# A change to a kernel

A Trainium2 kernel in raw Bass for eight cores. Each change is traced through the code before it is run; then its result is given, and at the end why.

## The inputs

From the reference program:

~~~python
D_MODEL = 1024
BATCH = 8
SEQ = 2048
DEPTH = 2
HEAD_DIM = 64
CONV_CH = D_MODEL // 4
LRU_WIDTH = D_MODEL // 4
LRU_HEADS = LRU_WIDTH // HEAD_DIM
ATT_WIDTH = D_MODEL // 2
ATT_HEADS = ATT_WIDTH // HEAD_DIM
D_MIX = CONV_CH + LRU_WIDTH + ATT_WIDTH
D_IN_PROJ = 2 * CONV_CH + 2 * LRU_WIDTH + 3 * ATT_WIDTH
IN_SPLITS = (CONV_CH, 2 * CONV_CH, 2 * CONV_CH + LRU_WIDTH, 2 * CONV_CH + 2 * LRU_WIDTH,
             2 * CONV_CH + 2 * LRU_WIDTH + ATT_WIDTH, 2 * CONV_CH + 2 * LRU_WIDTH + 2 * ATT_WIDTH)
CONV_KERNEL = 31
LRU_CONV_KERNEL = 4
LRU_C = 8.0
DILATED_PATTERNS = ((128, 1), (512, 4), (2048, 16))
ROPE_THETA = 10000.0
N_MEM = 256
MEM_HEADS = 4
MEM_HEAD_DIM = D_MODEL // MEM_HEADS
D_FF = 2816
FFN_CONV_KERNEL = 3
EPS = 1e-6
def setup_inputs(seed: int = 0) -> dict:
    key = jax.random.key(seed)
    ks = iter(jax.random.split(key, 40))
    L = DEPTH
    f32 = jnp.float32
    def nrm(shape, fan_in):
        return jax.random.normal(next(ks), shape, f32) * (fan_in ** -0.5)
    def gain(shape):
        return 1.0 + 0.05 * jax.random.normal(next(ks), shape, f32)
    def bias(shape):
        return 0.02 * jax.random.normal(next(ks), shape, f32)
    x = jax.random.normal(next(ks), (BATCH, SEQ, D_MODEL), f32)
    mem = jax.random.normal(next(ks), (BATCH, N_MEM, D_MODEL), f32)
    u = jax.random.uniform(next(ks), (L, LRU_WIDTH), f32, 0.9, 0.999)
    a0 = u ** (1.0 / LRU_C)
    lru_lambda = jnp.log(a0) - jnp.log1p(-a0)
    blk = LRU_WIDTH // LRU_HEADS
    return {
        "x": x,
        "mem": mem,
        "g_mix_pre": gain((L, D_MODEL)),
        "w_in": nrm((L, D_MODEL, D_IN_PROJ), D_MODEL),
        "conv_w": nrm((L, CONV_KERNEL, CONV_CH), CONV_KERNEL),
        "conv_b": bias((L, CONV_CH)),
        "conv_ln_g": gain((L, CONV_CH)),
        "conv_ln_b": bias((L, CONV_CH)),
        "lru_conv_w": nrm((L, LRU_CONV_KERNEL, LRU_WIDTH), LRU_CONV_KERNEL),
        "lru_conv_b": bias((L, LRU_WIDTH)),
        "lru_w_a": nrm((L, LRU_HEADS, blk, blk), blk),
        "lru_b_a": bias((L, LRU_WIDTH)),
        "lru_w_i": nrm((L, LRU_HEADS, blk, blk), blk),
        "lru_b_i": bias((L, LRU_WIDTH)),
        "lru_lambda": lru_lambda,
        "w_out": nrm((L, D_MIX, D_MODEL), D_MIX),
        "g_mix_post": gain((L, D_MODEL)),
        "g_mem_pre": gain((L, D_MODEL)),
        "g_mem_kv": gain((L, D_MODEL)),
        "w_mem_q": nrm((L, D_MODEL, D_MODEL), D_MODEL),
        "w_mem_kv": nrm((L, D_MODEL, 2 * D_MODEL), D_MODEL),
        "w_mem_o": nrm((L, D_MODEL, D_MODEL), D_MODEL),
        "g_mem_post": gain((L, D_MODEL)),
        "g_ffn_pre": gain((L, D_MODEL)),
        "w_up": nrm((L, D_MODEL, 2 * D_FF), D_MODEL),
        "ffn_conv_w": nrm((L, FFN_CONV_KERNEL, 2 * D_FF), FFN_CONV_KERNEL),
        "ffn_conv_b": bias((L, 2 * D_FF)),
        "w_down": nrm((L, D_FF, D_MODEL), D_FF),
        "g_ffn_post": gain((L, D_MODEL)),
    }
~~~

## The kernel

This version passes the check below. Parts that the changes do not touch are left out, as marked.

~~~python
import contextlib
import numpy as np
import concourse.bass as bass
import concourse.mybir as mybir
from concourse.bass_utils import run_bass_kernel_spmd
F32 = mybir.dt.float32
BF16 = mybir.dt.bfloat16
AF = mybir.ActivationFunctionType
ALU = mybir.AluOpType
S = 2048
D = 1024
NL = 2
TB = 512
NTB = 4
NMEM = 256
DFF = 2816
NGC = 22
HT = 1024
# ... lines 19 to 24 left out
               ("conv_ln_b", 2), ("lru_conv_w", 8), ("lru_conv_b", 2), ("lru_b_a", 2), ("lru_b_i", 2),
               ("lru_lambda", 2), ("ffn_conv_w", 132), ("ffn_conv_b", 44)]:
    PC[_n] = _o
    _o += _w
NPAR = -(-_o // 8) * 8
W_IN_EXT = 2560
SEMAPHORES = ["setup_sp", "setup_pool", "masks", "xin0", "xin1", "xin2", "xin3", "xin4", "sqv", "xst0", "xst1", "xre0", "xre1", "consts", "full", "sq", "rs", "h", "x",
# ... lines 32 to 38 stand in the diff
    return slice(h * HT, (h + 1) * HT)
class Book:
    def __init__(self, handles, past):
        self.handles, self.past = handles, past
        self.count = {s: 0 for s in handles}
        self.spot = {}
        self.seen = {}
        self.bank_of, self.in_bank, self.next_bank, self.held = {}, {}, 0, {}
        self.rings, self.slot_of = {}, {}
    def hit(self, sem, *events, by=1):
        self.count[sem] += by
        for e in events:
            self.spot[e] = (sem, self.count[sem])
        return self.handles[sem], by
    def due(self, engine, *events):
        args = []
        for e in events:
            if self.past is None:
                continue
            sem, value = self.past.spot[e]
            if self.seen.get((engine, sem), 0) < value:
                self.seen[(engine, sem)] = value
                args.append((self.handles[sem], value))
        return args
    def open_tile(self, tile, banks=1, hold=False, at=None):
        b = self.next_bank if at is None else at
        while at is None and b % banks or any(b + i in self.held for i in range(banks)):
            b = (b + 1) % 8
        self.next_bank = (b + banks) % 8
        emptied = []
        for i in range(b, b + banks):
            if i in self.in_bank and ("emptied", self.in_bank[i]) not in emptied:
                emptied.append(("emptied", self.in_bank[i]))
            self.in_bank[i] = tile
            if hold:
                self.held[i] = tile
        self.bank_of[tile] = b
        return b, emptied
    def close_tile(self, tile):
        self.held = {b: t for b, t in self.held.items() if t != tile}
    def bank(self, tile):
        return self.bank_of[tile] if self.past is None else self.past.bank_of[tile]
# ... lines 81 to 88 left out
class Weave:
    def __init__(self):
        self.sides = []
    def add(self, side, delay=0, every=1):
        one = [side, delay, every]
        self.sides.append(one)
        return one
# ... lines 96 to 98 left out
    def tick(self):
        for one in list(self.sides):
            if one[1] > 0:
                one[1] -= 1
            else:
                one[1] = one[2] - 1
                self.step(one)
    def finish(self, *some):
        for one in (some or list(self.sides)):
            while one in self.sides:
                self.step(one)
class Weights:
    def __init__(self):
        self.order = []
        for l in range(NL):
# ... lines 114 to 120 stand in the diff
        self.asked = 0
    def slot(self, w):
        return self.index[w] % 4
def program(nc, bk, wts, dr, sb, psum):
    ps = [psum[:, b * TB:(b + 1) * TB] for b in range(8)]
    XH, HH, PAR, MSK, MEAN, IDENT, CST = (sb[n] for n in ("XH", "HH", "PAR", "MSK", "MEAN", "IDENT", "CST"))
    SQY, SQX, RS, WS = (sb[n] for n in ("SQY", "SQX", "RS", "WS"))
# ... lines 128 to 131 left out
    MT, MN, KM, VM, AM, BM, PM, DN, WK, WQ, WO = (sb[n] for n in ("MT", "MN", "KM", "VM", "AM", "BM", "PM", "DN", "WK", "WQ", "WO"))
# ... lines 133 to 142 left out
    def mixed(kc):
        return CA[:, kc, :] if kc < 2 else (BG[:, kc - 2, :] if kc < 4 else QT[:, kc - 4, :])
    def yt(h, c):
        return YFH[h][:, c, :] if c < 4 else YFX[0][:, c - 4, :]
    def pe_stat_y(pe, nm):
        tile = ("norm", nm)
        b, emptied = bk.open_tile(tile, 2, hold=True)
        for c in range(8):
            for w in bk.due("pe", ("consts",), ("sq", nm, c), *(emptied if c == 0 else [])):
                pe.wait_ge(*w)
            for tq in range(2):
                mm = pe.matmul(ps[b + tq], MEAN, SQY[:, bk.slot("sqy", (nm, c)), tbs(tq)], start=c == 0, stop=c == 7)
            mm.then_inc(*bk.hit("full", ("sq_used", nm, c), *([("full", tile)] if c == 7 else [])))
            yield
        bk.close_tile(tile)
    def pe_stat_x(pe, nm):
        tile = ("norm", nm)
        b, emptied = bk.open_tile(tile, 2, hold=True)
# ... lines 161 to 165 left out
                    *bk.hit("full", ("sq_used", nm, c, tq), *([("full", tile)] if c == 7 and tq == 1 else [])))
            yield
        bk.close_tile(tile)
    def act_root(act, nm, width=HT):
        tile = ("norm", nm)
        b = bk.bank(tile)
# ... lines 172 to 222 left out
    def dve_post(dve, nm, src):
# ... lines 224 to 231 left out
        for c in range(8):
# ... lines 233 to 236 left out
            dve.tensor_tensor(out=XH[h][:, c, :], in0=XH[h][:, c, :], in1=src(h, c), op=ALU.add).then_inc(
# ... lines 238 to 243 left out
        b, emptied = bk.open_tile(tile)
        s = wts.slot(w)
        for kc in range(8):
# ... lines 247 to 249 left out
        mm.then_inc(*bk.hit("full", ("full", tile), *([("w_used", w)] if used else [])))
    def pe_half(pe, tile, w, rhs, events):
        b, emptied = bk.open_tile(tile, 2)
# ... lines 253 to 258 left out
        mm.then_inc(*bk.hit("full", ("full", tile), ("w_used", w)))
# ... lines 260 to 266 left out
    def pool_feed(pool, last):
        while wts.asked <= min(last, len(wts.order) - 1):
            n = wts.asked
            w = wts.order[n]
            for x in bk.due("pool", *([("w_used", wts.order[n - 4])] if n >= 4 else [])):
                pool.wait_ge(*x)
            pool.dma_start(out=WS[:, n % 4, :, :], in_=w_source(w)).then_inc(*bk.hit("ws%d" % (n % 4), ("w", w), by=16))
            wts.asked += 1
# ... lines 275 to 279 left out
        for oc in range(8):
            pe_half(pe, ("y", l, kind, h, oc), (wname, l, h, oc), lambda kc, tq: src(kc)[:, tbs(2 * h + tq)], lambda kc: [])
            weave.tick()
    def act_y(act, l, kind, h, oc, dst, before):
# ... lines 284 to 288 left out
        act.activation(out=SQY[:, slot, :], in_=pair(bk.bank(tile)), func=AF.Square).then_inc(*bk.hit("sq", ("sq", nm, oc)))
        for w in bk.due("act", *before):
            act.wait_ge(*w)
        act.copy(out=dst(h, oc), in_=pair(bk.bank(tile))).then_inc(*bk.hit("y", tile, ("emptied", tile)))
    def act_proj_out(act, weave, l, kind, h, free):
        for oc in range(8):
# ... lines 295 to 326 left out
        b, emptied = bk.open_tile(tile)
        for kc in range(8):
# ... lines 329 to 331 left out
        mm.then_inc(*bk.hit("full", ("full", tile)))
    def act_project(act, weave, l, h):
# ... lines 334 to 337 left out
        for i in range(8):
# ... lines 339 to 344 left out
            act.copy(out=VS[:, blk % 2, :, :].rearrange("p a (c d) -> p a c d", c=3)[:, :, 0:3:2, :],
                     in_=ps[bk.bank(tile)].rearrange("p (a c d) -> p a c d", a=4, c=2)).then_inc(
                *bk.hit("vs", ("v_staged", l, blk), ("emptied", tile)))
            weave.tick()
        for ch in range(2):
            for tq in range(2):
# ... lines 351 to 355 left out
                act.activation(out=SGT[:, tq, :], in_=ps[bk.bank(tile)], func=AF.Sigmoid).then_inc(
# ... lines 357 to 359 left out
    def act_b(act, l, h, ch):
        for tq in range(2):
# ... lines 362 to 365 left out
            act.copy(out=BX[:, ch, 4 + tb * TB:4 + (tb + 1) * TB], in_=ps[bk.bank(tile)]).then_inc(
                *bk.hit("bx", ("bx", l, ch, tb), ("emptied", tile)))
        for tq in range(2):
# ... lines 369 to 372 left out
            act.activation(out=BG[:, ch, tbs(tb)], in_=ps[bk.bank(tile)], func=AF.Gelu_apprx_tanh).then_inc(
# ... lines 374 to 421 left out
    def dve_rope(dve, l, h, g, tq, qk):
        tb = 2 * h + tq
        n, slot = rotation(h, g, tq, qk)
        for i, (ab, cs) in enumerate(((0, 0), (1, 1), (0, 1), (1, 0))):
# ... lines 426 to 428 left out
            dve.tensor_tensor(out=RT[:, i, :], in0=ps[bk.bank(tile)], in1=CSN[:, tq, cs, :], op=ALU.mult).then_inc(
                *bk.hit("rope", ("rope", l, h, n, i), *([("emptied", tile)] if i >= 2 else [])))
        for ab in range(2):
# ... lines 432 to 434 left out
            dve.tensor_tensor(out=STG[h][:, slot, ab, :], in0=RT[:, 2 * ab, :], in1=RT[:, 2 * ab + 1, :],
                              op=(ALU.subtract, ALU.add)[ab]).then_inc(*bk.hit("rot", ("rot", l, h, n, ab)))
    def pool_project(pool, l):
# ... lines 438 to 441 left out
        pool.dma_start(out=WV.rearrange("p k (a c) -> p k a c", a=4), in_=dr["w_in"][l, 16:20].rearrange("a p k c -> p k a c")).then_inc(
            *bk.hit("wv", ("wv", l), by=16))
        pool.dma_start(out=IDENT, in_=dr["ident"][:, 0:128]).then_inc(*bk.hit("setup_pool", ("ident", l), by=16))
        pool.dma_start(out=EYE, in_=dr["ident"][:, 128:160]).then_inc(*bk.hit("setup_pool", ("ident", l), by=16))
        for a in range(4):
            pool.dma_start(out=GW[:, a, :], in_=dr["gw"][l, a]).then_inc(*bk.hit("gw", ("gw", l), by=16))
# ... lines 448 to 451 left out
        pool.dma_start(out=MSK.rearrange("p a t -> p (a t)"), in_=dr["msk"]).then_inc(*bk.hit("masks", ("masks", l), by=16))
        pool_feed(pool, wts.index[("in", l, 1, 1)] + 4)
        pool_mix(pool, l)
    def sp_project(sp, l, h):
        for tq in range(2):
# ... lines 457 to 463 left out
            for i, name in enumerate(("cos", "sin")):
                sp.dma_start(out=CSN[:, tq, i, :], in_=dr[name][:, tbs(tb)]).then_inc(*bk.hit("csn%d" % tq, ("csn", l, tb), by=16))
        if l == 0 and h == 0:
            for w in bk.due("sp", ("w", ("in", 0, 0, 8))):
                sp.wait_ge(*w)
            for c in range(8):
                sp.dma_start(out=XH[1][:, c, :], in_=dr["xT"][c * 128:(c + 1) * 128, hts(1)]).then_inc(
# ... lines 471 to 474 left out
        for i, (g, tq) in enumerate(GROUPS):
            for qk in range(2):
# ... lines 477 to 479 left out
                for hd in range(4):
                    for ab in range(2):
                        at = 64 * (hd % 2) + 32 * ab
                        sp.dma_start(out=(QT, KT)[qk][at:at + 32, 2 * g + hd // 2, tbs(2 * h + tq)],
                                     in_=STG[h][32 * hd:32 * hd + 32, slot, ab, :]).then_inc(*bk.hit("mv%d" % slot, ("moved", l, h, n), by=16))
# ... lines 485 to 489 left out
                sp.dma_start(out=dr["vd"][:, 128 * blk:128 * blk + 128, :].rearrange("a t c -> t a c"), in_=VS[:, blk % 2, :, :]).then_inc(
                    *bk.hit("vd%d" % (blk % 2), ("v_out", l, blk), by=16))
    def sp_store_x(sp, l, h, c):
        for w in bk.due("sp", ("x", (l - 1, "ffn_post", h), c)):
            sp.wait_ge(*w)
        sp.dma_start(out=dr["xd"][h, c], in_=XH[h][:, c, :]).then_inc(*bk.hit("xst%d" % h, ("x_stored", l, h), by=16))
# ... lines 496 to 534 left out
        b, emptied = bk.open_tile(tile, 2, at=2 * (t % 2))
# ... lines 536 to 548 left out
        mm.then_inc(*bk.hit("full", ("full", tile)))
# ... lines 550 to 578 left out
        mm.then_inc(*bk.hit("full", ("pv_done", l, u), *([("full", tile)] if t in LAST else []),
                            *([("v_used", l, p, pat)] if m == 3 and i == 1 else [])))
# ... lines 581 to 609 left out
            mm.then_inc(*bk.hit("full", ("full", tile)))
    def pe_ln(pe, l, tb, kind):
        tile = (kind, l, tb)
        b, emptied = bk.open_tile(tile, at=7)
# ... lines 614 to 617 left out
        mm.then_inc(*bk.hit("full", ("full", tile)))
# ... lines 619 to 624 left out
        b, emptied = bk.open_tile(tile, at=6)
        for w in bk.due("pe", *emptied, ("gw", l), ("ub", l, it)):
            pe.wait_ge(*w)
        pe.matmul(ps[6], GW[:, 2 * a + ch, :], UB[:, tbs(tq)], start=True, stop=True).then_inc(*bk.hit("full", ("full", tile)))
# ... lines 629 to 753 left out
    def dve_mix(dve, l):
        dve_lambda(dve, l)
        for t in range(NU + 5):
# ... lines 757 to 764 left out
            if t - 4 in LAST:
# ... lines 766 to 771 left out
                ins.then_inc(*bk.hit("attn", ("attn", l, p, m)))
# ... lines 773 to 777 left out
        for at, name in ((8, "lru_b_a"), (10, "lru_b_i"), (12, "conv_ln_g"), (14, "conv_ln_b")):
# ... lines 779 to 781 left out
    def dve_beside(dve, l, t):
        for tb in range(NTB):
            k = t - PERIOD * tb
            if k == 19:
                for ch in range(2):
                    for w in bk.due("dve", ("full", ("mean", l, tb)), ("conv", l, ch, tb), ("mean_in", l, ch, tb)):
                        dve.wait_ge(*w)
                    dve.scalar_tensor_tensor(out=AC[tb % 2][:, ch, :], in0=ps[7], scalar=-D / 256.0, in1=AC[tb % 2][:, ch, :], op0=ALU.mult,
                                             op1=ALU.add).then_inc(*bk.hit("ln", ("centred", l, ch, tb), *([("emptied", ("mean", l, tb))] if ch else [])))
# ... lines 791 to 796 left out
            if k == 27:
                for ch in range(2):
                    for w in bk.due("dve", ("silu", l, ch, tb), ("scaled", l, ch, tb)):
                        dve.wait_ge(*w)
                    dve.tensor_scalar(out=AC[tb % 2][:, ch, :], in0=AC[tb % 2][:, ch, :], scalar1=par(l, "conv_ln_g", ch),
                                      scalar2=par(l, "conv_ln_b", ch), op0=ALU.mult, op1=ALU.add).then_inc(*bk.hit("ln", ("z", l, ch, tb)))
# ... lines 803 to 813 left out
    def dve_tap(dve, l, it, j):
        ch, hf = it_at(it)
        src = BX[:, ch, 1 + j + HT * hf:1 + j + HT * hf + HT]
        if j == 0:
            for w in bk.due("dve", ("bpad", l), *[("bx", l, ch, tb) for tb in range(2 * hf + 2)], *([("ub", l, it - 1), ("iu", l, it - 1)] if it else [*stored(l, 1), *moved(l, 1)])):
                dve.wait_ge(*w)
            dve.tensor_scalar(out=U, in0=src, scalar1=par(l, "lru_conv_w", 4 * ch), scalar2=par(l, "lru_conv_b", ch),
                              op0=ALU.mult, op1=ALU.add).then_inc(*bk.hit("u", ("u", l, it, 0)))
        else:
            for w in bk.due("dve", ("u", l, it, j - 1)):
                dve.wait_ge(*w)
            dve.scalar_tensor_tensor(out=U, in0=src, scalar=par(l, "lru_conv_w", 4 * ch + j), in1=U, op0=ALU.mult, op1=ALU.add).then_inc(
                *bk.hit("u", ("u", l, it, j)))
    def dve_recur(dve, l, it, n):
# ... lines 828 to 832 left out
        elif n == 1:
# ... lines 834 to 838 left out
            dve.tensor_tensor_scan(out=T1, data0=T2, data1=T3, initial=CST[:, 16:17] if hf else 0.0, op0=ALU.mult, op1=ALU.add).then_inc(
# ... lines 840 to 846 left out
    def sp_mix(sp, l):
# ... lines 848 to 851 left out
        for h in range(2):
            for w in bk.due("sp", *done[h]):
                sp.wait_ge(*w)
            for c in range(8):
                sp.dma_start(out=XH[h][:, c, :], in_=dr["xd"][h, c] if l else dr["xT"][c * 128:(c + 1) * 128, hts(h)]).then_inc(
                    *bk.hit("xre%d" % h, ("x_back", l, h), by=16))
        for w in bk.due("sp", ("attn", l, 3, 3), ("cat", l, 1, 3)):
            sp.wait_ge(*w)
        for c in range(8):
            sp.dma_start(out=MT[:, c, :], in_=dr["memT"][c * 128:(c + 1) * 128, :]).then_inc(*bk.hit("memx", ("memx", l), by=16))
    def sp_taps(sp, l, n):
        tb, ch = n // 2, n % 2
        before = [("full", ("conv", l, ch_, tb_)) for tb_, ch_ in [((n - 3) // 2, (n - 3) % 2)] if n >= 3]
        for w in bk.due("sp", ("upad", l), *[("glu", l, ch, i) for i in range(tb + 1)], ("h", l, "mix_pre", 7, 1), *stored(l, 1), *before):
            sp.wait_ge(*w)
        for c in range(4):
            for i in range(4):
                at = 2 + i + TB * tb
                wd = TB + 28 - (i == 3)
                sp.dma_start(out=X4[32 * i:32 * i + 32, n % 3, c, 0:wd], in_=UPB[32 * c:32 * c + 32, ch, at:at + wd]).then_inc(
                    *bk.hit("xf%d" % (n % 3), ("x4", l, n), by=16))
    def sp_values(sp, l, n):
        p, pat = n // 3, (2, 0, 1)[n % 3]
        slot, prev = bk.take("vr", 5, (p, pat)) if l == 0 else (bk.slot("vr", (p, pat)), [((n - 5) // 3, (2, 0, 1)[(n - 5) % 3])] if n >= 5 else [])
        before = [("v_used", l, *key) for key in prev]
# ... lines 877 to 882 left out
        src = dr["vd"][p]
# ... lines 884 to 890 left out
        sp.dma_start(out=dst.rearrange("p (m r) c -> p m r c", m=4) if pat == 1 else dst, in_=src).then_inc(
            *bk.hit("vr%d" % slot, ("v_in", l, p, pat), by=16))
    def pe_kv_stat(pe, l):
        nm = (l, "kv", 0)
        b, emptied = bk.open_tile(("norm", nm), hold=True)
        for c in range(8):
            for w in bk.due("pe", ("sq", nm, c), *(emptied if c == 0 else [])):
                pe.wait_ge(*w)
            mm = pe.matmul(ps[b][:, 0:NMEM], MEAN, SQX[:, bk.slot("sqx", (nm, c)), 0:NMEM], start=c == 0, stop=c == 7)
            mm.then_inc(*bk.hit("full", ("sq_used", nm, c), *([("full", ("norm", nm))] if c == 7 else [])))
            if c % 2:
                if c == 7:
                    bk.close_tile(("norm", nm))
                yield
# ... lines 905 to 911 stand in the diff
        tile = (name, l, i)
        b, emptied = bk.open_tile(tile)
# ... lines 914 to 920 stand in the diff
    def pe_a(pe, l, hd, d):
        tile = ("am", l, hd, d)
        b, emptied = bk.open_tile(tile, 2)
        for dd in range(4):
            for j in (2 * hd, 2 * hd + 1):
                for w in bk.due("pe", *emptied, ("w", ("mq", l, j)), ("km", l, hd)):
                    pe.wait_ge(*w)
                mm = pe.matmul(ps[b + dd // 2][:, NMEM * (dd % 2):NMEM * (dd % 2) + NMEM], w_tile(("mq", l, j))[:, 4 * d + dd, :], KM[:, j, :],
                               start=j % 2 == 0, stop=j % 2 == 1)
        mm.then_inc(*bk.hit("full", ("full", tile), *([("w_used", ("mq", l, j)) for j in (2 * hd, 2 * hd + 1)] if d else [])))
    def pe_b(pe, l, hd, kt):
        tile = ("bm", l, 2 * hd + kt)
        b, emptied = bk.open_tile(tile, 2)
        for n in range(2):
            for j in (2 * hd, 2 * hd + 1):
                for w in bk.due("pe", *emptied, ("w", ("mo", l, j)), ("vm", l, hd)):
                    pe.wait_ge(*w)
                mm = pe.matmul(ps[b + n], VM[:, j, 128 * kt:128 * kt + 128], w_tile(("mo", l, j))[:, 4 * n:4 * n + 4, :].rearrange("p a c -> p (a c)"),
                               start=j % 2 == 0, stop=j % 2 == 1)
        mm.then_inc(*bk.hit("full", ("full", tile), *([("w_used", ("mo", l, j)) for j in (2 * hd, 2 * hd + 1)] if kt else [])))
    def pe_scores_mem(pe, weave, l, h, hd):
        for kt in range(2):
            tile = ("cs", l, h, hd, kt)
            b, emptied = bk.open_tile(tile, 2)
            at = NMEM * hd + 128 * kt
            for tq in range(2):
                for dc in range(8):
                    for w in bk.due("pe", *emptied, ("am", l, hd, dc // 4), ("h", l, "mem_pre", dc, h)):
                        pe.wait_ge(*w)
                    mm = pe.matmul(ps[b + tq], AM[:, dc, at:at + 128], HH[h][:, dc, tbs(tq)], start=dc == 0, stop=dc == 7)
            mm.then_inc(*bk.hit("full", ("full", tile)))
            weave.tick()
    def pe_den_mem(pe, l, h, hd):
        tile = ("cd", l, h, hd)
        b, emptied = bk.open_tile(tile, 2)
        for kt in range(2):
            for tq in range(2):
                for w in bk.due("pe", *emptied, ("pm", l, h, hd, kt)):
                    pe.wait_ge(*w)
                mm = pe.matmul(ps[b + tq], MEAN, PM[:, 2 * hd + kt, tbs(tq)], start=kt == 0, stop=kt == 1)
        mm.then_inc(*bk.hit("full", ("full", tile)))
    def pe_s(pe, weave, l, h):
        for hd in range(4):
            pe_scores_mem(pe, weave, l, h, hd)
            if hd:
                pe_den_mem(pe, l, h, hd - 1)
    def pe_y_part(pe, l, h, oc, kcs, b, emptied):
        for tq in range(2):
            for kc in kcs:
                for w in bk.due("pe", *emptied, ("bm", l, kc), ("pn", l, h, kc // 2, kc % 2)):
                    pe.wait_ge(*w)
                mm = pe.matmul(ps[b + tq], BM[:, kc, 128 * oc:128 * oc + 128], PM[:, kc, tbs(tq)], start=kc == 0, stop=kc == 7)
# ... lines 973 to 990 stand in the diff
        nm = (l, "kv", 0)
        for c in range(8):
            slot, prev = bk.take("sqx", 4, (nm, c))
            for w in bk.due("act", ("memx", l), *[("sq_used", *key) for key in prev]):
                act.wait_ge(*w)
            act.activation(out=SQX[:, slot, 0:NMEM], in_=MT[:, c, :], func=AF.Square).then_inc(*bk.hit("sq", ("sq", nm, c)))
            if c % 2:
# ... lines 998 to 1000 left out
    def act_kv(act, l, name, i):
# ... lines 1002 to 1004 left out
        act.copy(out=(KM if name == "km" else VM)[:, 2 * i:2 * i + 2, :].rearrange("p a t -> p (a t)"), in_=ps[bk.bank(tile)]).then_inc(
            *bk.hit(name, (name, l, i), ("emptied", tile)))
    def act_a(act, l, hd, d):
        tile = ("am", l, hd, d)
        for w in bk.due("act", ("full", tile)):
            act.wait_ge(*w)
        act.copy(out=AM[:, 4 * d:4 * d + 4, NMEM * hd:NMEM * hd + NMEM], in_=pair(bk.bank(tile)).rearrange("p (a t) -> p a t", a=4)).then_inc(
            *bk.hit("am", ("am", l, hd, d), ("emptied", tile)))
    def act_b_mem(act, l, kc):
        tile = ("bm", l, kc)
        for w in bk.due("act", ("full", tile)):
            act.wait_ge(*w)
        act.copy(out=BM[:, kc, :], in_=pair(bk.bank(tile))).then_inc(*bk.hit("bm", ("bm", l, kc), ("emptied", tile)))
    def act_s(act, weave, l, h):
        for hd in range(4):
            for kt in range(2):
# ... lines 1021 to 1023 left out
                act.activation(out=PM[:, 2 * hd + kt, :], in_=pair(bk.bank(tile)), func=AF.Exp, scale=1.0 / 16.0).then_inc(
                    *bk.hit("pm", ("pm", l, h, hd, kt), ("emptied", tile)))
                weave.tick()
            if hd:
                act_den_mem(act, l, h, hd - 1)
    def act_den_mem(act, l, h, hd):
        tile = ("cd", l, h, hd)
        n = 4 * h + hd
        for w in bk.due("act", ("full", tile), *([("pn", l, (n - 2) // 4, (n - 2) % 4, 1)] if n >= 2 else [])):
            act.wait_ge(*w)
        act.activation(out=DN[:, n % 2, :], in_=pair(bk.bank(tile)), func=AF.Ln, scale=float(D)).then_inc(
            *bk.hit("den", ("den_ln", l, h, hd), ("emptied", tile)))
        for w in bk.due("act", ("den_ln", l, h, hd)):
            act.wait_ge(*w)
        act.activation(out=DN[:, n % 2, :], in_=DN[:, n % 2, :], func=AF.Exp, scale=-1.0).then_inc(*bk.hit("den", ("den", l, h, hd)))
    def dve_kv_norm(dve, l):
        nm = (l, "kv", 0)
        for c in range(8):
            for w in bk.due("dve", ("rs", nm), ("memx", l)):
                dve.wait_ge(*w)
            dve.scalar_tensor_tensor(out=MN[:, c, :], in0=MT[:, c, :], scalar=par(l, "g_mem_kv", c), in1=RS[:, bk.slot("rs", nm), 0:NMEM],
                                     op0=ALU.mult, op1=ALU.mult).then_inc(*bk.hit("memn", ("memn", l, c), *([("rs_used", nm)] if c == 7 else [])))
    def dve_share(dve, l, h, hd):
        for kt in range(2):
            for w in bk.due("dve", ("den", l, h, hd), ("pm", l, h, hd, kt)):
                dve.wait_ge(*w)
            p = PM[:, 2 * hd + kt, :]
            dve.tensor_tensor(out=p, in0=p, in1=DN[:, hd % 2, :], op=ALU.mult).then_inc(*bk.hit("pn", ("pn", l, h, hd, kt)))
    def some(side, n):
        for _ in range(n):
            next(side, None)
# ... lines 1055 to 1067 stand in the diff
                pool.wait_ge(*w)
# ... lines 1069 to 1081 stand in the diff
    HG = NGC // 2
    def conv_buf(gc, which):
        return (UU if which else GT)[:, gc % 2, :]
    def pe_up(pe, weave, l, h):
        for gc, which in UP:
            pe_half(pe, ("up", l, h, gc, which), ("up", l, h, gc, which), lambda kc, tq: HH[h][:, kc, tbs(tq)],
                    lambda kc: [("h", l, "ffn_pre", kc, h)])
            weave.tick()
    def pe_down(pe, weave, l, h):
        at = {}
        for n, (oc, part) in enumerate(DOWN):
            tile = ("y", l, "ffn_post", h, oc)
            b, emptied = at.get(oc) or bk.open_tile(tile, 2)
            at[oc] = (b, [])
# ... lines 1096 to 1102 left out
            mm.then_inc(*bk.hit("full", ("wd_used", l, n), *([("full", tile)] if part else [])))
            if part:
                weave.tick()
    def act_up(act, weave, l, h):
        for gc, which in UP:
            cc = gc + NGC * which
            tile = ("up", l, h, gc, which)
            b = bk.bank(tile)
# ... lines 1111 to 1113 left out
            if h == 0:
                act.copy(out=FIX[:, cc, 0:2], in_=psum[:, b * TB + HT - 2:b * TB + HT]).then_inc(*bk.hit("halo", ("halo", l, cc)))
            out = conv_buf(gc, which)
            if h:
                for w in bk.due("act", ("fix", l)):
# ... lines 1119 to 1122 left out
            act.activation(out=out[:, 2 * h:HT], in_=psum[:, b * TB + 2 * h:b * TB + HT], func=AF.Identity, bias=par(l, "ffn_conv_b", cc),
                           scale=par(l, "ffn_conv_w", 3 * cc + 2)).then_inc(*bk.hit("ug", ("ug", tile)))
            if which == 0 and gc:
                act_gelu(act, l, h, gc - 1)
            weave.tick()
        act_gelu(act, l, h, NGC - 1)
    def act_gelu(act, l, h, gc):
        for w in bk.due("act", ("conv", ("up", l, h, gc, 0))):
            act.wait_ge(*w)
        act.activation(out=conv_buf(gc, 0), in_=conv_buf(gc, 0), func=AF.Gelu_apprx_tanh).then_inc(*bk.hit("gelu", ("gelu", l, h, gc)))
    def act_down(act, weave, l, h):
        for oc in range(8):
            act_y(act, l, "ffn_post", h, oc, yf, yf_free(l, h, oc))
            weave.tick()
    def yf_free(l, h, c):
        if c < 4:
            return []
        return [] if h else [("y_used", l, "mem_post", 1, 7)]
    def dve_up(dve, weave, l, h):
        for gc, which in UP:
            cc = gc + NGC * which
            tile = ("up", l, h, gc, which)
            b = bk.bank(tile)
            out = conv_buf(gc, which)
            for w in bk.due("dve", ("ug", tile)):
                dve.wait_ge(*w)
            dve.scalar_tensor_tensor(out=out[:, 1:HT], in0=psum[:, b * TB:b * TB + HT - 1], scalar=par(l, "ffn_conv_w", 3 * cc + 1),
                                     in1=out[:, 1:HT], op0=ALU.mult, op1=ALU.add).then_inc(*bk.hit("tap", ("tap", tile)))
            for w in bk.due("dve", ("tap", tile)):
                dve.wait_ge(*w)
            dve.scalar_tensor_tensor(out=out[:, 2:HT], in0=psum[:, b * TB:b * TB + HT - 2], scalar=par(l, "ffn_conv_w", 3 * cc),
                                     in1=out[:, 2:HT], op0=ALU.mult, op1=ALU.add).then_inc(
                *bk.hit("tap", ("conv", tile), ("emptied", tile)))
            weave.tick()
    def dve_fix(dve, l):
# ... lines 1158 to 1160 left out
        for w in bk.due("dve", ("halo", l, 2 * NGC - 1)):
            dve.wait_ge(*w)
        dve.tensor_tensor(out=FIX[:, :, 2], in0=FIX[:, :, 1], in1=w1, op=ALU.mult)
        dve.tensor_tensor(out=FIX[:, :, 0], in0=FIX[:, :, 0], in1=w0, op=ALU.mult).then_inc(*bk.hit("fix", ("fix_a", l)))
# ... lines 1165 to 1167 left out
        dve.tensor_tensor(out=FIX[:, :, 0], in0=FIX[:, :, 0], in1=FIX[:, :, 2], op=ALU.add).then_inc(*bk.hit("fix", ("fix_b", l)))
        for w in bk.due("dve", ("fix_b", l)):
            dve.wait_ge(*w)
        for t in range(2):
            ins = dve.tensor_tensor(out=FIX[:, :, t], in0=FIX[:, :, t], in1=bias, op=ALU.add)
        ins.then_inc(*bk.hit("fix", ("fix", l)))
    def pool_wd(pool, l, n):
        oc, part = DOWN[n % len(DOWN)]
        if n == 0:
            before = [("full", ("y", l, "mem_post", 1, 7))]
# ... lines 1178 to 1181 left out
        pool.dma_start(out=WD[:, n % 3, :, :], in_=dr["w_dn"][l, oc, :, HG * part:HG * part + HG, :]).then_inc(
            *bk.hit("wd%d" % (n % 3), ("wd", l, n), by=16))
    def pool_product(pool, l, h, gc):
        before = []
        if gc == 0:
            before = [("full", ("y", l, "ffn_post", 0, 7))] if h else []
        for w in bk.due("pool", ("gelu", l, h, gc), ("conv", ("up", l, h, gc, 1)), *before):
            pool.wait_ge(*w)
        pool.tensor_tensor(out=G[:, gc, :], in0=conv_buf(gc, 0), in1=conv_buf(gc, 1), op=ALU.mult).then_inc(*bk.hit("g", ("g", l, h, gc)))
    def pool_ffn(pool, l, h):
        nd = len(DOWN)
        for gc in range(NGC):
            n = wts.index[("up", l, h, gc, 0)]
            pool_feed(pool, n + 4)
            if gc:
                pool_product(pool, l, h, gc - 1)
            pool_feed(pool, n + 5)
# ... lines 1199 to 1204 left out
    with nc.Block() as block:
        @block.tensor
        def _(pe):
            weave = Weave()
            for l in range(NL):
# ... lines 1210 to 1212 left out
                weave.add(pe_stat_y(pe, (l, "mix_post", 0)), 1)
                kv = weave.add(pe_kv_stat(pe, l), 4)
                pe_proj_out(pe, weave, l, "out", "mix_post", 0, mixed)
                weave.finish(kv)
                weave.add(pe_stat_y(pe, (l, "mix_post", 1)), 1)
                pre = weave.add(pe_stat_x(pe, (l, "mem_pre", 0)), 3)
                pe_proj_out(pe, weave, l, "out", "mix_post", 1, mixed)
                for i in range(4):
                    pe_kv(pe, l, "km", i)
                    weave.tick()
                weave.finish()
# ... lines 1224 to 1226 left out
                weave.add(pe_stat_x(pe, (l, "mem_pre", 1)), 2)
                pe_s(pe, weave, l, 0)
                for i in range(4):
                    pe_kv(pe, l, "vm", i)
                    weave.tick()
                    if i == 0:
                        pe_den_mem(pe, l, 0, 3)
                weave.finish()
                for kc in range(8):
                    pe_b(pe, l, kc // 2, kc % 2)
                weave.add(pe_stat_y(pe, (l, "mem_post", 0)), 1)
# ... lines 1238 to 1245 stand in the diff
                pe_up(pe, weave, l, 0)
                weave.finish()
                weave.add(pe_stat_y(pe, (l, "ffn_post", 0)), 1)
                pe_down(pe, weave, l, 0)
                if l + 1 < NL:
                    weave.add(pe_stat_x(pe, (l + 1, "mix_pre", 0)), 7, 4)
                pe_up(pe, weave, l, 1)
                weave.finish()
                weave.add(pe_stat_y(pe, (l, "ffn_post", 1)), 1)
                pe_down(pe, weave, l, 1)
                weave.finish()
        @block.scalar
        def _(act):
            weave = Weave()
            for l in range(NL):
# ... lines 1261 to 1263 left out
                weave.add(act_kv_norm(act, l), 3)
                act_proj_out(act, weave, l, "mix_post", 0, lambda c: [])
                weave.finish()
                act_root(act, (l, "mix_post", 0))
                weave.add(act_pre(act, (l, "mem_pre", 0)), 2)
                act_proj_out(act, weave, l, "mix_post", 1, lambda c: [("y_used", l, "mix_post", 0, c)] if c >= 4 else [])
                weave.add(act_root_side(act, (l, "mix_post", 1)))
                for i in range(4):
                    act_kv(act, l, "km", i)
                    weave.tick()
                weave.finish()
# ... lines 1275 to 1277 left out
                weave.add(act_pre(act, (l, "mem_pre", 1)), 1)
                act_s(act, weave, l, 0)
                for i in range(4):
                    act_kv(act, l, "vm", i)
                    weave.tick()
                    if i == 0:
                        act_den_mem(act, l, 0, 3)
                weave.finish()
                for kc in range(8):
                    act_b_mem(act, l, kc)
                act_proj_out(act, weave, l, "mem_post", 0, lambda c: [("y_used", l, "mix_post", 1, c)] if c >= 4 else [])
                weave.add(act_root_side(act, (l, "mem_post", 0)))
                weave.add(act_pre(act, (l, "ffn_pre", 0)), 2)
                act_s(act, weave, l, 1)
                weave.finish()
                act_den_mem(act, l, 1, 3)
                act_proj_out(act, weave, l, "mem_post", 1, lambda c: [("y_used", l, "mem_post", 0, c)] if c >= 4 else [])
                weave.finish()
                weave.add(act_root_side(act, (l, "mem_post", 1)), 1)
                weave.add(act_pre(act, (l, "ffn_pre", 1)), 5, 3)
                act_up(act, weave, l, 0)
                weave.finish()
                act_down(act, weave, l, 0)
                weave.add(act_root_side(act, (l, "ffn_post", 0)), 1)
                if l + 1 < NL:
                    weave.add(act_pre(act, (l + 1, "mix_pre", 0)), 6, 4)
                act_up(act, weave, l, 1)
                weave.finish()
# ... lines 1306 to 1308 left out
        def _(dve):
# ... lines 1310 to 1315 left out
            for l in range(NL):
# ... lines 1317 to 1320 left out
                for h in range(2):
                    run(dve_post(dve, (l, "mix_post", h), yt))
# ... lines 1323 to 1327 left out
                post, pre = dve_post(dve, (l, "mem_post", 0), yt), dve_pre(dve, (l, "ffn_pre", 0))
# ... lines 1329 to 1344 left out
                weave.finish()
# ... lines 1346 to 1356 left out
        def _(sp):
            for l in range(NL):
                sp.dma_start(out=PAR[:, l, :], in_=dr["par"][l]).then_inc(*bk.hit("setup_sp", ("par",), by=16))
            for c in range(8):
                sp.dma_start(out=XH[0][:, c, :], in_=dr["xT"][c * 128:(c + 1) * 128, hts(0)]).then_inc(
                    *bk.hit("xin%d" % (c // 2), ("x_in", 0, c // 2), by=16))
# ... lines 1363 to 1368 left out
            for h in range(2):
                for c in range(8):
                    for w in bk.due("sp", ("x", (NL - 1, "ffn_post", h), c)):
                        sp.wait_ge(*w)
                    sp.dma_start(out=dr["outT"][c * 128:(c + 1) * 128, hts(h)], in_=XH[h][:, c, :]).then_inc(*bk.hit("out", ("out",), by=16))
            sp.wait_ge(bk.handles["out"], 16 * 16)
def sbuf_map(nc):
    base = -(-nc.sbuf_base // 64) * 64
    t = {}
    def put(name, shape, dtype, offset):
        n = int(np.prod(shape[1:])) * (4 if dtype == F32 else 2)
        t[name] = nc.alloc_sbuf_tensor_at(name, shape, dtype, offset=offset)[:]
        return offset + n
# ... lines 1382 to 1425 left out
    o = put("GW", [128, 4, 128], BF16, o)
    o = put("OS", [128, 2, 2, TB], F32, o)
    o = put("R2", [128, 2, TB], F32, o)
    o = put("AC1", [128, 2, TB], F32, o)
    put("EYE", [128, 32], BF16, o)
    t["AC"] = [t["AC0"], t["AC1"]]
    put("WQ", [128, 4, 8, 128], BF16, z)
# ... lines 1433 to 1441 stand in the diff
    put("DN", [128, 2, HT], F32, o)
    put("MT", [128, 8, NMEM], F32, o)
    o = put("G", [128, NGC, HT], BF16, z)
    o = put("YFX0", [128, 4, HT], F32, o)
    o = put("WD", [128, 3, NGC // 2, 128], BF16, o)
    put("YFX1", [128, 4, HT], F32, o)
    o = put("GT", [128, 2, HT], F32, o)
# ... lines 1449 to 1452 left out
def build_once(past):
    nc = bass.Bass("TRN2", target_bir_lowering=False)
    dr = {}
    for name, shape in (("xT", [D, S]), ("memT", [D, NMEM]), ("par", [NL, 128, NPAR]), ("w_in", [NL, W_IN_EXT // 128, 128, 8, 128]),
                        ("gw", [NL, 4, 128, 128]), ("w_out", [NL, 8, 128, 8, 128]), ("w_mq", [NL, 8, 128, 8, 128]),
                        ("w_mkv", [NL, 16, 128, 8, 128]), ("w_mo", [NL, 8, 128, 8, 128]), ("w_up", [NL, 2 * NGC, 128, 8, 128]),
                        ("w_dn", [NL, 8, 128, NGC, 128]), ("cos", [128, S]), ("sin", [128, S]), ("msk", [128, 3 * TB]),
                        ("ident", [128, 160])):
        dr[name] = nc.dram_tensor(name, shape, F32, kind="ExternalInput").ap()
    dr["vd"] = nc.dram_tensor("vd", [4, S, 192], BF16).ap()
    dr["xd"] = nc.dram_tensor("xd", [2, 8, 128, HT], F32).ap()
    dr["outT"] = nc.dram_tensor("outT", [D, S], F32, kind="ExternalOutput").ap()
    with contextlib.ExitStack() as es:
# ... lines 1466 to 1468 left out
        bk = Book(handles, past)
        program(nc, bk, Weights(), dr, sb, psum)
# ... lines 1471 to 1489 left out
def _prep_shared(inp):
# ... lines 1491 to 1527 left out
    return {
        "par": par, "w_in": tile_w(w_in_ext), "gw": gw, "w_out": tile_w(f(inp["w_out"])), "w_mq": np.ascontiguousarray(f(inp["w_mem_q"]).transpose(0, 2, 1)).reshape(NL, 8, 128, 8, 128),
        "w_mkv": tile_w(f(inp["w_mem_kv"])), "w_mo": f(inp["w_mem_o"]).reshape(NL, 8, 128, 8, 128), "w_up": tile_w(f(inp["w_up"])),
# ... lines 1531 to 1547 left out
~~~

## The check

Each version is built for the chip and then run in the instruction-level simulator with its race detector on. The run must end, and the outputs must be finite and agree with the reference within bounds. A version can fail by a data race, a semaphore race, a deadlock, NaN or inf, wrong values, a read of memory that it has not written, or a refusal by the build. The simulator fills memory that was never written with NaN and refuses most reads of bytes that still belong to an earlier tile. The race detector takes semaphore waits and drains, with what follows from them, as order. Queue order serves between TensorE's matmuls and transposes, except in the row-tile case below; on another engine it does not order a compute instruction's write after an earlier compute instruction's read, whatever the distance. It also counts as data races, when nothing orders them, two engines on one PSUM bank and 32-partition quadrant, reads included; two matmuls from different row tiles of one tiling mode into one bank and quadrant; and two Pool instructions in which different Q7 cores both read or both write the same 16 partitions, the cores being counted from each operand's start partition. A wait on an engine's compute instruction covers its earlier compute instructions. Most reads of SBUF or PSUM bytes last written under another tensor's name are refused, padding included.

## Change 1, to the kernel above

~~~diff
--- before.py
+++ after.py
@@ -32,7 +32,7 @@
               "y", "ynorm", "ws0", "ws1", "ws2", "ws3", "wv", "gw", "csn0", "csn1", "ones_v", "rope", "rot", "mv0", "mv1", "mv2", "mv3", "xf0", "xf1", "xf2", "vs", "vd0", "vd1",
               "vr0", "vr1", "vr2", "vr3", "vr4", "pexp", "o_out", "rinv", "attn", "diag", "glu_s", "glu", "conv", "ln", "silu",
               "bx", "bg", "lam", "lamv", "u", "ub", "gate", "decay", "beta", "a2", "sqp", "lru", "memx", "memn", "km", "vm", "pm",
-              "den", "pn", "am", "bm", "wk0", "wk1", "wq0", "wq1", "wo", "ug", "halo", "tap", "gelu", "fix", "g", "wd0", "wd1", "wd2", "out"]
+              "den", "pn", "am", "bm", "wk0", "wk1", "wk2", "wk3", "wq0", "wq1", "wo0", "wo1", "ug", "halo", "tap", "gelu", "fix", "g", "wd0", "wd1", "wd2", "out"]
 def tbs(tb):
     return slice(tb * TB, (tb + 1) * TB)
 def hts(h):
@@ -114,7 +114,7 @@
             for h in range(2):
                 self.order += [("in", l, h, i) for i in (4, 6, 8, 9, 10, 11, 5, 7, 12, 13, 14, 15, 2, 0, 3, 1)]
             self.order += [("out", l, h, oc) for h in range(2) for oc in range(8)]
-            self.order += [("mq", l, j) for j in range(4)] + [("mo", l, j) for j in (0, 1, 2, 3, 6, 7)]
+            self.order += [("mq", l, j) for j in range(4)] + [("mo", l, j) for j in range(4)]
             for h in range(2):
                 self.order += [("up", l, h, gc, which) for gc in range(NGC) for which in range(2)]
         self.index = {w: n for n, w in enumerate(self.order)}
@@ -905,7 +905,7 @@
     def w_tile(w):
         if w[0] == "mq" and w[2] >= 4:
             return WQ[:, w[2] - 4, :, :]
-        if w[0] == "mo" and w[2] in (4, 5):
+        if w[0] == "mo" and w[2] >= 4:
             return WO[:, w[2] - 4, :, :]
         return WS[:, wts.slot(w), :, :]
     def pe_kv(pe, l, name, i):
@@ -914,7 +914,7 @@
         for o in range(2):
             oc = 2 * i + o
             for kc in range(8):
-                for w in bk.due("pe", *emptied, ("wk", l, name, oc // 4), ("memn", l, kc)):
+                for w in bk.due("pe", *emptied, ("wk", l, name, oc // 2), ("memn", l, kc)):
                     pe.wait_ge(*w)
                 mm = pe.matmul(ps[b][:, NMEM * o:NMEM * o + NMEM], WK[:, oc, kc, :], MN[:, kc, :], start=kc == 0, stop=kc == 7)
         mm.then_inc(*bk.hit("full", ("full", tile)))
@@ -973,18 +973,27 @@
         if kcs[-1] == 7:
             mm.then_inc(*bk.hit("full", ("full", ("y", l, "mem_post", h, oc))))
     def pe_y(pe, weave, l, h):
-        early = 3 if h else 0
+        if h == 0:
+            for oc in range(8):
+                pe_y_part(pe, l, h, oc, range(8), *bk.open_tile(("y", l, "mem_post", h, oc), 2))
+                weave.tick()
+            return
         at = {}
-        for kcs in ((0, 1, 2, 3), (4, 5), (6, 7)):
-            for oc in range(early):
-                if oc not in at:
-                    at[oc] = bk.open_tile(("y", l, "mem_post", h, oc), 2)
+        for oc in range(2):
+            at[oc] = bk.open_tile(("y", l, "mem_post", h, oc), 2)
+            pe_y_part(pe, l, h, oc, (0, 1, 2, 3), *at[oc])
+            if oc == 0:
+                pe_den_mem(pe, l, h, 3)
+        weave.finish()
+        at[2] = bk.open_tile(("y", l, "mem_post", h, 2), 2, at=bk.bank(("cd", l, h, 3)))
+        pe_y_part(pe, l, h, 2, (0, 1, 2, 3), *at[2])
+        weave.add(pe_stat_y(pe, (l, "mem_post", 1)), 3)
+        for kcs in ((4, 5), (6, 7)):
+            for oc in range(3):
                 pe_y_part(pe, l, h, oc, kcs, *at[oc])
                 if kcs[-1] == 7:
                     weave.tick()
-                if kcs[0] == 0 and oc == 0:
-                    pe_den_mem(pe, l, h, 3)
-        for oc in range(early, 8):
+        for oc in range(3, 8):
             pe_y_part(pe, l, h, oc, range(8), *bk.open_tile(("y", l, "mem_post", h, oc), 2))
             weave.tick()
     def act_kv_norm(act, l):
@@ -1055,13 +1064,13 @@
     def pool_wk(pool, l, name, i, *before):
         for w in bk.due("pool", *before):
             pool.wait_ge(*w)
-        oc = 4 * i + 8 * (name == "vm")
-        pool.dma_start(out=WK[:, 4 * i:4 * i + 4, :, :], in_=dr["w_mkv"][l, oc:oc + 4].rearrange("a p k c -> p a k c")).then_inc(
+        oc = 2 * i + 8 * (name == "vm")
+        pool.dma_start(out=WK[:, 2 * i:2 * i + 2, :, :], in_=dr["w_mkv"][l, oc:oc + 2].rearrange("a p k c -> p a k c")).then_inc(
             *bk.hit("wk%d" % i, ("wk", l, name, i), by=16))
     def pool_cross(pool, l):
-        pool_wk(pool, l, "km", 0, ("attn", l, 3, 3))
-        pool_feed(pool, wts.index[("out", l, 0, 5)])
-        pool_wk(pool, l, "km", 1)
+        for i in range(4):
+            pool_feed(pool, wts.index[("out", l, 0, 4)] + 2 * i)
+            pool_wk(pool, l, "km", i, ("attn", l, 3, 3))
         pool_feed(pool, wts.index[("mq", l, 2)])
         for i in range(2):
             for w in bk.due("pool", ("full", ("y", l, "mix_post", 1, 7))):
@@ -1069,13 +1078,14 @@
             pool.dma_start(out=WQ[:, 2 * i:2 * i + 2, :, :], in_=dr["w_mq"][l, 4 + 2 * i:6 + 2 * i].rearrange("a p k c -> p a k c")).then_inc(
                 *bk.hit("wq%d" % i, *[("w", ("mq", l, 4 + 2 * i + j)) for j in range(2)], by=16))
             pool_feed(pool, wts.index[("mq", l, 3)])
+        for i in range(4):
+            pool_wk(pool, l, "vm", i, ("full", ("km", l, i)))
+        pool_feed(pool, wts.index[("mo", l, 3)])
         for i in range(2):
-            pool_wk(pool, l, "vm", i, ("full", ("km", l, 3)))
-        pool_feed(pool, wts.index[("mo", l, 3)])
-        for w in bk.due("pool", ("full", ("am", l, 3, 1))):
-            pool.wait_ge(*w)
-        pool.dma_start(out=WO, in_=dr["w_mo"][l, 4:6].rearrange("a p k c -> p a k c")).then_inc(
-            *bk.hit("wo", *[("w", ("mo", l, j)) for j in (4, 5)], by=16))
+            for w in bk.due("pool", ("y_used", l, "mix_post", 1, 4 + i)):
+                pool.wait_ge(*w)
+            pool.dma_start(out=WO[:, 2 * i:2 * i + 2, :, :], in_=dr["w_mo"][l, 4 + 2 * i:6 + 2 * i].rearrange("a p k c -> p a k c")).then_inc(
+                *bk.hit("wo%d" % i, *[("w", ("mo", l, 4 + 2 * i + j)) for j in range(2)], by=16))
         pool_feed(pool, wts.index[("up", l, 0, 0, 0)] + 3)
     UP = [(gc, which) for gc in range(NGC) for which in range(2)]
     DOWN = [(0, 0), (1, 0), (0, 1), (1, 1)] + [(oc, part) for oc in range(2, 8) for part in range(2)]
@@ -1238,8 +1248,6 @@
                 pe_y(pe, weave, l, 0)
                 weave.add(pe_stat_x(pe, (l, "ffn_pre", 0)), 3)
                 pe_s(pe, weave, l, 1)
-                weave.finish()
-                weave.add(pe_stat_y(pe, (l, "mem_post", 1)), 3)
                 pe_y(pe, weave, l, 1)
                 weave.finish()
                 weave.add(pe_stat_x(pe, (l, "ffn_pre", 1)), 6, 3)
@@ -1433,9 +1441,9 @@
     o = put("PM", [128, 8, HT], BF16, z)
     o = put("AM", [128, 8, 4 * NMEM], BF16, o)
     o = put("MN", [128, 8, NMEM], BF16, o)
-    put("WO", [128, 2, 8, 128], BF16, o)
     o = put("KM", [128, 8, NMEM], BF16, o)
     o = put("VM", [128, 8, NMEM], BF16, o)
+    put("WO", [128, 4, 8, 128], BF16, o)
     o += 4 * HT * 4
     put("WK", [128, 8, 8, 128], BF16, o)
     o = put("BM", [128, 8, D], BF16, o)
~~~

### Trace

1. Hunks in diff order.
 - `SEMAPHORES`: adds `wk2`, `wk3`; `wo` becomes `wo0`, `wo1`.
 - `Weights.order`: `mo` drops 6 and 7 and keeps j = 0..3; a layer has 144 entries, formerly 146.
 - `w_tile`: `mo` j >= 4 reads `WO[:, j-4]`.
 - `pe_kv`: waits on piece `oc // 2` of `WK`.
 - `pe_y`: for h = 1, oc 0 and 1 start before `weave.finish()`; oc 2 is placed on the bank of `("cd", l, h, 3)`; `pe_stat_y` is added inside.
 - `pool_wk`/`pool_cross`: four two-chunk loads, new interleave with feeds, two `WO` loads waiting on `y_used`.
 - Block: a `weave.finish()` and a `weave.add` leave the caller.
 - `sbuf_map`: `WO` is [128,4,8,128], placed after `VM`.

2. Semaphores. Every `hit` name exists: `"wk%d"` with i = 0..3, `"wo%d"` with i = 0..1, and no line still uses `wo`. The net growth is three names. Each wk semaphore gets 16 per DMA: km l=0 gives 16, vm 32, km l=1 48. The vm load waits `("full", ("km", l, i))`, and PE waited for the km load before those matmuls, so no two loads share one count in flight. wo0 gets 16, then 32 a layer later, after PE consumed the first. No mixing.

3. Slot arithmetic. A layer has 32 in + 16 out + 4 mq + 4 mo + 88 up = 144, a multiple of 4. mo j reuses the slot of mq j, and the first four up tiles reuse mo 0..3. `pool_feed` waits `w_used` of `order[n-4]`: for mo that is mq 0..3, hit in `pe_a` at d = 1; for up it is mo 0..3, hit in `pe_b` at kt = 1. Mo 4..7 get `w_used` events nobody waits on, and are not in `order`. `w_tile` never calls `slot` on them. Closed.

4. WK pieces. `oc = 2 * i + 8 * (name == "vm")` loads two chunks into `WK[:, 2*i:2*i+2]`; `pe_kv` i reads chunks 2i and 2i+1 and waits piece `oc // 2` = i. A vm piece overwrites only what km i read, and waits for its full. Shapes are [128,2,8,128] on both sides; the cast from F32 to BF16 is issued from Pool, where the Trainium skill's DMA page allows casts. Is the first write too early over the mix-phase buffers? It still waits `("attn", l, 3, 3)`, and each piece is now issued behind a feed that waited on more output-projection matmuls (piece 0 after out 0,0; piece 2 after out 0,4). The old second half followed out 0,1. No piece moved earlier.

5. Pool order. `pool_project` already fed through out 0,3. The loop feeds to out 0,4, 0,6, 1,0 and 1,2, each needing `w_used` of an entry four back, then a km piece. Could PE need a km piece before releasing those? PE runs `pe_proj_out` 0 and 1 before `pe_kv`, and `pe_kv_stat` reads no WK. No cycle.

6. WO place. Bytes from z: PM 16384, AM 16384, MN, KM and VM 4096 each: 45056. G is 22*1024*2 = 45056, so WO starts exactly at YFX0. WO is 8192 bytes; `WO[:, 0:2]` is 4096 bytes, one YFX0 chunk (c = 4), `WO[:, 2:4]` is c = 5. The loads wait `("y_used", l, "mix_post", 1, 4 + i)`, for the same chunk; this is the event that `act_proj_out` of mem_post 0 uses before overwriting it. The hit of `y_used` is left out, but its existing use has that meaning. WK begins at +16384 and does not overlap.

7. Who overwrites WO? Act's copies of mem_post 0, oc 4 and 5. They wait for the full tile from `pe_y`, and PE runs all `pe_b` before `pe_y`; the skill's TensorE page has matmuls completing in program order, so the WO reads precede. Act rewrites YFX0 before DVE reads it, so names agree. Does the wait close a cycle? mix_post 1's post needs stat_y, woven into the proj and km loop, with km pieces issued earlier on Pool. It does not.

8. Banks in `pe_y` h = 1, by pairs modulo 4. Let p be the pair of oc 0 in `pe_y` h = 0. The stat_y (delay 1) opens on tick 2 at p+2; oc 7 ends on p+1. In `pe_s` 1: cs 0,0 p+3; cs 0,1 p; tick 2 closes stat_y; cs 1,0 p+1; cs 1,1 p+2; tick 4 opens stat_x at p+3, held. Then den0 p, cs 2 p+1 and p+2, den1 p, cs 3 p+1 and p+2, den2 p. Eight ticks give stat_x five steps (c 0..4), so it is still held.

9. Then at[0] = p+1, den3 = p+2, at[1] = p (after den2 emptied), three distinct pairs beside p+3. `weave.finish()` closes p+3. at[2] = p+2, taken by `at=`, with emptied of den3. No open accumulation is overwritten: could oc 3 wrap onto one? next_bank is p+3, waiting on act's root of ffn_pre 0. Three ticks at kc 6,7 use up delay 3; the tick after oc 3 opens stat_y at p, waiting for emptied of y oc 1. All of oc 0..2 is issued by then. Act squares oc 0 and oc 1 before needing a stat only if the SQY ring has at least two slots; the count is left out, and a slot index implies more than one.

10. Deadlock around the moved finish. Act runs `act_s` 1, `weave.finish()`, then `act_den_mem(1, 3)`. Before PE's finish, PE needs: emptied of cs 3 tiles and den2 (all inside `act_s`), pm of hd 3 (same), and pn of hd 0 and 1. Act's remaining squares in its finish need PE's c = 5 at most in advance, which PE issues in its own finish after those parts. at[2] needs den3's Ln, after act's finish; PE has finished stat_x before. No cycle there.

11. Does DVE deliver pn(1,1) before `dve_pre` of ffn_pre 0, which needs the complete stat? That order is in left-out lines. pn(1,0) must come first, because `act_den_mem(1, 2)` waits it before the root. den(1,1) is ready in `act_s` before that root too, so the natural order shares hd 1 first, but no printed line proves it.

12. `pe_y_part` itself: each tile gets kc 0..3, 4..5, 6..7 with start only at kc 0, in its own banks; full is hit at kc 7, also for `range(8)`. The h = 0 path issues the same work as before with early = 0.

13. Weighing. The riskiest new access is the WO load over YFX0, closed by `bk.due("pool", ("y_used", l, "mix_post", 1, 4 + i))` with matching bytes and by act's wait on full for the overwrite. The remaining doubt is the DVE order in step 11, a possible deadlock only. Nothing found fails on printed lines; the forecast is a pass.

Verdict before the run: it passes the check (chance of passing: 80 in 100).

### Result

The version passed the check.

## Why change 1 passed

A near version deadlocked:

~~~text
DeadlockException: Deadlock detected!
simulate(): machine quiescent with 5 timeline(s) still parked — deadlock:
  Core 0: PE waits for ACT, ACT waits for PE.
  Core 0: PE is stuck at I-4273 (EventSemaphore, just before kernel.py:972): s_y (Sem119) is 24 and must be >= 25. ACT I-14570 (TensorCopy, kernel.py:292) would add 1, but comes 2 instructions after I-14568, where ACT is stuck; 71 more instructions would add to it.
  Core 0: ACT is stuck at I-14568 (EventSemaphore, just before kernel.py:289): s_full (Sem114) is 444 and must be >= 445. PE I-4301 (Matmult, kernel.py:972) would add 1, but comes 28 instructions after I-4273, where PE is stuck; 779 more instructions would add to it.
[cut]
~~~

From that version to this one:

~~~diff
--- before.py
+++ after.py
@@ -986,5 +986,5 @@
                 pe_den_mem(pe, l, h, 3)
         weave.finish()
-        at[2] = bk.open_tile(("y", l, "mem_post", h, 2), 2)
+        at[2] = bk.open_tile(("y", l, "mem_post", h, 2), 2, at=bk.bank(("cd", l, h, 3)))
         pe_y_part(pe, l, h, 2, (0, 1, 2, 3), *at[2])
         weave.add(pe_stat_y(pe, (l, "mem_post", 1)), 3)
~~~

The easiest place to break is the bank of the third tile. In `pe_y` for h = 1, oc 0 and oc 1 have only kc 0..3 issued when oc 2 opens. Counting pairs as the trace does, oc 0 sits on p+1, the last denominator on p+2, oc 1 on p, and the held `pe_stat_x` tile on p+3. After oc 1, `self.next_bank = (b + banks) % 8` points at p+1.

The near version opens oc 2 with no `at`, so it gets p+1, oc 0's own pair, and `open_tile` returns the `emptied` event of oc 0. That event is hit by `act.copy(...)` in `act_y`, which comes after the wait for oc 0's `full`; and `full` is hit only at kc 7, later on PE than oc 2's first part.

The message fits: PE waits for `s_y` 25, to be given by a TensorCopy on ACT; ACT waits for `s_full` 445, to be given by a Matmult 28 instructions behind PE's stop. The message names no tile, but the counts do. The copies of mix_post 0, mix_post 1 and mem_post 0 in the first layer give `s_y` eight each, 24 in all, so the 25th is oc 0 of mem_post 1. From oc 2's first matmul up to oc 0's last there are 24 matmuls, and the first waits on `pn` for kc 4..7 add four instructions, which makes the 28.

With `at=bk.bank(("cd", l, h, 3))` oc 2 takes p+2. Its `emptied` comes from the Ln in `act_den_mem`, which ACT runs before its mem_post copies for h = 1. The rule comes from the code.

On a chip. No chip run of this version is shown, and a pass in the simulator leaves that open.

The trace in hindsight. The forecast was right. Steps 8 and 9 decided it: the pair walk gives p+1, p+2, p and the held p+3, and places oc 2 on the denominator's pair by `at=`. A recount of ticks and pairs agrees. Step 9 did not say where oc 2 would land without `at=`; the near run shows that. 

Step 9 rested on a guess about the SQY ring, "a slot index implies more than one". Steps 6, 10 and 11 rested on left-out lines: the hit of `y_used`, the SQX limit, and the DVE order of `pn` before `dve_pre`. The pass settles step 11's deadlock doubt and the SQY doubt for the simulator.

To carry over. When several accumulation tiles stay open together and a rotating allocator hands out banks, walk the rotation, skips over held banks included. Check that no new tile receives the bank of one whose last matmul is issued later on the same engine.
